# A change to a kernel

A Trainium2 kernel in Tile for eight cores. Each change is traced through the code before it is run; then its result is given, and at the end why.

## The inputs

From the reference program:

~~~python
D_MODEL = 1024
BATCH = 1
SEQ = 2048
DEPTH = 2
GRID_W = 64
CTX_LEN = 256
N_MIXERS = 2
N_A = (DEPTH + 1) // 2
N_B = DEPTH // 2
N_HEADS = 8
NOPE_DIM = 128
ROPE_DIM = 64
V_DIM = 128
Q_LORA = 384
KV_LORA = 256
ATTN_W = N_HEADS * V_DIM
MLA_IN = Q_LORA + KV_LORA + ROPE_DIM + ATTN_W
ROPE_BASE = 10000.0
Q_BLOCK = 128
CONV_W = D_MODEL
CONV_K = 31
CONV_PAD = CONV_K // 2
EPS = 1e-6
kernel_name = "hybrid_mla_conformer_prefix_dit"
_drawn_inputs = setup_float32
def setup_float32(seed: int = 0) -> dict:
    key = jax.random.key(0)
    ks = iter(jax.random.split(key, 32))
    f32 = jnp.float32
    def nrm(shape, scale):
        return jax.random.normal(next(ks), shape, f32) * scale
    d = D_MODEL
    return {
        "x": nrm((BATCH, SEQ, d), 1.0),
        "c": nrm((BATCH, d), 1.0),
        "ctx": nrm((BATCH, CTX_LEN, d), 1.0),
        "c_ctx": nrm((d,), 1.0),
        "w_mod": nrm((DEPTH, d, 3 * d), 0.3 * d ** -0.5),
        "b_mod": nrm((DEPTH, 3 * d), 0.01),
        "g_pre": 1.0 + nrm((DEPTH, d), 0.02),
        "g_post": 1.0 + nrm((DEPTH, d), 0.02),
        "mla_w_in": nrm((N_A, d, MLA_IN), d ** -0.5),
        "mla_g_q": 1.0 + nrm((N_A, Q_LORA), 0.02),
        "mla_w_uq": nrm((N_A, Q_LORA, N_HEADS * (NOPE_DIM + ROPE_DIM)), Q_LORA ** -0.5),
        "mla_g_kv": 1.0 + nrm((N_A, KV_LORA), 0.02),
        "mla_w_ukv": nrm((N_A, KV_LORA, N_HEADS * (NOPE_DIM + V_DIM)), KV_LORA ** -0.5),
        "mla_w_o": nrm((N_A, ATTN_W, d), ATTN_W ** -0.5),
        "cv_w_in": nrm((N_B, d, 3 * CONV_W), d ** -0.5),
        "cv_w_dw": nrm((N_B, CONV_K, 1, CONV_W), CONV_K ** -0.5),
        "cv_b_dw": nrm((N_B, CONV_W), 0.01),
        "cv_g_ln": 1.0 + nrm((N_B, CONV_W), 0.02),
        "cv_b_ln": nrm((N_B, CONV_W), 0.01),
        "cv_w_o": nrm((N_B, CONV_W, d), CONV_W ** -0.5),
    }
def setup_float32(seed=0):
    import zlib
    import numpy as np
    out = dict(_drawn_inputs(seed))
    spreads = {}
    factors = {'ctx': 5.01,
     'c_ctx': 3.106,
     'b_mod': 3.262,
     'g_pre': 8.0,
     'g_post': 8.0,
     'mla_g_q': 8.0,
     'mla_g_kv': 8.0,
     'cv_b_dw': 46.778,
     'cv_g_ln': 35.909,
     'cv_b_ln': 64.0}
    for name, (base, spread) in spreads.items():
        noise = np.random.default_rng([zlib.crc32(name.encode()), seed]).standard_normal(out[name].shape)
        drawn = base * np.exp(spread * noise) if base else spread * noise
        out[name] = __import__('jax').numpy.asarray(drawn.astype(out[name].dtype))
    for name, factor in factors.items():
        out[name] = (out[name] * factor).astype(out[name].dtype)
    return out
def setup_inputs():
    return {k: jnp.asarray(v).astype(jnp.bfloat16) for k, v in setup_float32(0).items()}
~~~

## The kernel

This version passes the check below. Parts that the changes do not touch are left out, as marked.

~~~python
import math
import numpy as np
import concourse.bass as bass
from concourse import mybir
ACT = mybir.ActivationFunctionType
ALU = mybir.AluOpType
AX = mybir.AxisListType
BF = mybir.dt.bfloat16
F16 = mybir.dt.float16
F32 = mybir.dt.float32
CORES = ("core_a", "core_b", "hbm")
GROUPS = [list(range(8))]
EPS = 1e-6
NT = 320
def input_shard_spec():
    return {
        "ctx": (None, CORES, None),
        "w_mod": (None, None, CORES),
        "b_mod": (None, CORES),
        "mla_w_uq": (None, None, CORES),
        "mla_w_ukv": (None, None, CORES),
    }
def _rope_tables():
    half = 32
    freqs = (1.0 / (10000.0 ** (np.arange(0, half, 2, dtype=np.float32) / half))).astype(np.float32)
    t = np.arange(2048)
    rows = (t // 64).astype(np.float32)
    cols = (t % 64).astype(np.float32)
    ar = rows[None, :] * freqs[:, None]
    ac = cols[None, :] * freqs[:, None]
    cos = np.concatenate([np.cos(ar), np.cos(ar), np.cos(ac), np.cos(ac)], 0)
    sin = np.concatenate([-np.sin(ar), np.sin(ar), -np.sin(ac), np.sin(ac)], 0)
    return np.concatenate([cos, sin], 0).astype(np.float16)
def kernel(tc, ins, outs):
    nc = tc.nc
    tq_np = _rope_tables()
    tk_np = np.zeros((8, 128, 288), np.float16)
    for r in range(8):
        tk_np[r, :, 0:256] = tq_np[:, 256 * r:256 * r + 256]
        tk_np[r, 0:64, 256:288] = 1.0
    mask_np = np.ones((8, 128, 32), np.float16)
    mask_np[0, :, 0:16] = 0.0
    mask_np[7, :, 16:32] = 0.0
    e_np = (np.arange(128)[:, None] % 64 == np.arange(128)[None, :] % 64).astype(np.float16)
    i32_np = (np.arange(128)[:, None] % 32 == np.arange(32)[None, :]).astype(np.float16)
    eye_np = np.eye(128, dtype=np.float16)
    tq_d = nc.inline_tensor(tq_np, name="ropeq")
    tk_d = nc.inline_tensor(tk_np, name="ropek")
    mask_d = nc.inline_tensor(mask_np, name="halomask")
    e_d = nc.inline_tensor(e_np, name="foldmat")
    i32_d = nc.inline_tensor(i32_np, name="eyestack")
    eye_d = nc.inline_tensor(eye_np, name="eye16")
    u_dram = nc.dram_tensor("u_scratch", [1024, 288], F16, kind="Internal")
    wd_dram = nc.dram_tensor("wd_scratch", [1024, 32], BF, kind="Internal")
    pool_cm = tc.sbuf_pool(name="sb", bufs=1)
    psum_cm = tc.psum_pool(name="ps", bufs=1)
    with pool_cm as sb, psum_cm as ps:
        cur = [0]
        def alloc(shape, dt, name, at=None):
            n = mybir.dt.size(dt)
            for s in shape[1:]:
                n *= s
            n = (n + 31) // 32 * 32
            if at is None:
                off = cur[0]
                cur[0] += n
            else:
                off = at[0]
                at[0] += n
            return sb.tile(shape, dt, name=name, offset=off)
        banks = [ps.tile([128, 512], F32, name=f"bank{i}") for i in range(8)]
        ident = alloc([128, 128], F16, "ident")
        identb = alloc([128, 128], BF, "identb")
        ones = alloc([128, 128], BF, "ones")
        emat = alloc([128, 128], F16, "emat")
        i32m = alloc([128, 32], F16, "i32m")
# ... lines 77 to 81 left out
        msend0 = alloc([128, 6], F32, "msend0")
        msend1 = alloc([128, 4], F32, "msend1")
        coef = alloc([128, 64], F32, "coef")
        gp1 = alloc([1, 1024], BF, "gp1")
        gg1bc = alloc([128, 1024], F16, "gg1bc")
        xT = alloc([128, 8, NT], BF, "xT")
        sg = alloc([128, 8, 288], F16, "sg")
        wo = alloc([128, 8, 1024], BF, "wo")
        cwo = alloc([128, 8, 1024], BF, "cwo")
        wc = alloc([128, 256, 32], F16, "wc")
        osend = alloc([128, 8, 288], F16, "osend")
        ot = alloc([128, 8, 288], F16, "ot")
        small = alloc([128, 64], F32, "small")
        r1 = [cur[0]]
        win = alloc([128, 8, 1728], BF, "win", r1)
        wm0 = alloc([128, 8, 384], BF, "wm0", r1)
        wm1 = alloc([128, 8, 384], BF, "wm1", r1)
        wkr = alloc([128, 8, 128], BF, "wkr", r1)
        r1_end = r1[0]
        r1b = [cur[0]]
        cwin = alloc([128, 8, 3072], BF, "cwin", r1b)
        r1_end = max(r1_end, r1b[0])
        r2_start = r1_end
        r2 = [r2_start]
        kvall = alloc([128, 3, 8, 288], F16, "kvall", r2)
        cqall = alloc([128, 3, 8, 256], F16, "cqall", r2)
        r2f = [r2[0]]
        xin = alloc([128, 3, 1024], BF, "xin", r2f)
        vrow = alloc([56, 128], BF, "vrow", r2f)
        xn = alloc([128, 3, 1024], F16, "xn", r2f)
        h = alloc([128, 8, NT], F16, "h", r2f)
        cvec = alloc([128, 2, 8], BF, "cvec", r2f)
        csil = alloc([128, 8, 2], F16, "csil", r2f)
        csig = alloc([128, 2, 8], F32, "csig", r2f)
        bmt = alloc([1, 2, 384], BF, "bmt", r2f)
        rs0 = alloc([128, NT], F16, "rs0", r2f)
        lnt = alloc([128, NT], F32, "lnt", r2f)
        lsq = alloc([128, 5, 288], BF, "lsq", r2f)
        rsq = alloc([128, 2, 288], F16, "rsq", r2f)
        kvsend = alloc([128, 3, 288], F16, "kvsend", r2f)
        cqsend = alloc([128, 3, 256], F16, "cqsend", r2f)
        tk = alloc([128, 288], F16, "tk", r2f)
        abk = alloc([128, 288], F16, "abk", r2f)
        gsig = alloc([128, 2, 288], F16, "gsig", r2f)
        wd = alloc([32, 1024], BF, "wd", r2f)
        wdT = alloc([128, 8, 32], BF, "wdT", r2f)
        wv = alloc([128, 8, 4, 8], BF, "wv", r2f)
        r2a = [r2f[0]]
        uq = alloc([128, 3, 256], BF, "uq", r2a)
        ukv = alloc([128, 2, 256], BF, "ukv", r2a)
        qn = alloc([128, 2048], F16, "qn", r2a)
        qr = alloc([128, 2048], F16, "qr", r2a)
        kn = alloc([128, 2304], F16, "kn", r2a)
        v = alloc([128, 18, 129], F16, "v", r2a)
        r2b = [r2[0]]
        tq = alloc([128, 2048], F16, "tq", r2a)
        ab = alloc([128, 512], F16, "ab", r2b)
        pt_ = [alloc([128, 2304], F16, f"p{i}", r2b) for i in range(2)]
        ptr = [alloc([128, 18, 128], F16, f"ptr{i}", r2b) for i in range(3)]
        on = [alloc([128, 128], F16, f"on{i}", r2b) for i in range(2)]
        mx = [alloc([128, 8], F32, f"mx{i}", r2b) for i in range(4)]
        r2c = [r2_start]
        og = alloc([128, 8, 288], F16, "og", r2c)
        yg = alloc([128, 8, 288], F16, "yg", r2c)
        ysq = alloc([128, 8, 288], BF, "ysq", r2c)
        x1 = alloc([128, 8, 288], F16, "x1", r2c)
        h1 = alloc([128, 8, 288], F16, "h1", r2c)
        rsy = alloc([128, 288], F16, "rsy", r2c)
        rs1 = alloc([128, 288], F16, "rs1", r2c)
# ... lines 151 to 166 left out
        outsb = alloc([128, 2, 1024], BF, "outsb", r2c)
        r2d = [r1[0] * 0 + cur[0]]
        every = alloc([128, 8, 2, 1024], BF, "every", r2d)
        E_ = mybir.EngineType
        order_cm = tc.manual_schedule(engines={E_.PE, E_.DVE, E_.Activation, E_.SP, E_.Pool})
        with order_cm:
            pid = nc.sync.partition_id()
            xd = ins["x"][0]
            nc.sync.dma_start(out=xin[:, 0, :], in_=xd[bass.ds(pid * 256, 128), :])
            nc.sync.dma_start(out=xin[:, 1, :], in_=xd[bass.ds(pid * 256 + 128, 128), :])
            nc.scalar.dma_start(out=cvec[:, 0, :], in_=ins["c"][0].rearrange("(p k) -> p k", p=128))
            nc.scalar.dma_start(out=cvec[:, 1, :], in_=ins["c_ctx"].rearrange("(p k) -> p k", p=128))
            nc.scalar.dma_start(out=xin[32:64, 2, :], in_=ins["ctx"][0])
            nc.sync.dma_start(out=xin[0:16, 2, :], in_=xd[bass.ds((pid * 256 + 2032) % 2048, 16), :])
            nc.sync.dma_start(out=xin[16:32, 2, :], in_=xd[bass.ds((pid * 256 + 256) % 2048, 16), :])
            nc.scalar.dma_start(out=wm0[:], in_=ins["w_mod"][0].rearrange("(p k) n -> p k n", p=128))
            nc.scalar.dma_start(out=ident[:], in_=eye_d[:, :])
            nc.scalar.dma_start(out=bmt[:], in_=ins["b_mod"][:, :].unsqueeze(0))
            nc.vector.memset(ones[:], 1.0)
            nc.vector.memset(eps[:], EPS)
            nc.vector.memset(small[:, 0:3], 1024.0)
            nc.gpsimd.memset(v[:, :, 128:129], 1.0)
            nc.gpsimd.memset(wdT[:], 0.0)
            nc.gpsimd.memset(osend[:, 0, 0:16], 0.0)
            nc.gpsimd.memset(osend[:, 7, 16:32], 0.0)
            w = ins["mla_w_in"][0].rearrange("(k p) n -> p k n", p=128)
            nc.sync.dma_start(out=vrow[0:8, :], in_=ins["g_pre"][0].rearrange("(k n) -> k n", n=128))
            nc.sync.dma_start(out=win[:, :, 0:704], in_=w[:, :, 0:704])
            for i, ap in enumerate([ins["g_pre"][1], ins["g_post"][0], ins["cv_b_dw"][0], ins["cv_g_ln"][0], ins["cv_b_ln"][0]]):
                nc.sync.dma_start(out=vrow[8 * i + 8:8 * i + 16, :], in_=ap.rearrange("(k n) -> k n", n=128))
            nc.sync.dma_start(out=vrow[48:51, :], in_=ins["mla_g_q"][0].rearrange("(k n) -> k n", n=128))
            nc.sync.dma_start(out=vrow[51:53, :], in_=ins["mla_g_kv"][0].rearrange("(k n) -> k n", n=128))
            nc.sync.dma_start(out=tk[:], in_=tk_d[bass.ds(pid, 1), :, :].rearrange("o p n -> p (o n)"))
            nc.sync.dma_start(out=emat[:], in_=e_d[:, :])
            nc.sync.dma_start(out=win[:, :, 704:1728], in_=w[:, :, 704:1728])
            nc.sync.dma_start(out=uq[:, :, 0:192], in_=ins["mla_w_uq"][0].rearrange("(k p) n -> p k n", p=128))
            nc.sync.dma_start(out=ukv[:], in_=ins["mla_w_ukv"][0].rearrange("(k p) n -> p k n", p=128))
            nc.scalar.activation(csil[:].rearrange("p k s -> p s k"), cvec[:], ACT.Silu)
            nc.scalar.preload_act_table_set("natural_log_exp_and_others")
            mps = banks[7]
            def modulation(l, wm, ns):
                for i in range(3):
                    o = mps[:, i * 2:i * 2 + ns]
                    for k in range(8):
                        nc.tensor.matmul(o, lhsT=wm[:, k, 128 * i:128 * i + 128], rhs=csil[:, k, 0:ns], start=k == 0, stop=False)
                    nc.tensor.matmul(o, lhsT=bmt[0:1, l, 128 * i:128 * i + 128], rhs=ones[0:1, 0:ns], start=False, stop=True)
            def gather(dst, src, pattern):
                with tc.collective(replica_groups=GROUPS, shared_outs=[dst], sems=1) as cc:
                    (recv,) = cc.sems
                    inc = cc.remote_dma_broadcast_einops(dst, src, remote_sem=recv, repeat=pattern)
                    cc.wait_inc(recv, inc, acquire=[dst])
            def rstd(out, src, tmp, n):
                nc.scalar.activation(tmp, src, ACT.Ln, bias=eps[0:tmp.shape[0], :], scale=1.0 / n)
                nc.scalar.activation(out, tmp, ACT.Exp, scale=-0.5)
            nc.scalar.activation(xn[:, 0, :].bitcast(BF), xin[:, 0, :], ACT.Square, accum_out=small[:, 0:1])
            nc.vector.tensor_copy(identb[:], ident[:])
            nc.vector.tensor_tensor_reduce(xn[:, 1, :].bitcast(BF), xin[:, 1, :], xin[:, 1, :], 1.0, 0.0, ALU.mult, ALU.add, small[:, 1:2])
            nc.scalar.activation(xn[0:64, 2, :].bitcast(BF), xin[0:64, 2, :], ACT.Square, accum_out=small[0:64, 2:3])
            rstd(small[:, 8:11], small[:, 0:3], small[:, 4:7], 1024)
            for t in range(3):
                np_ = 128 if t < 2 else 64
                nc.vector.tensor_scalar(xn[0:np_, t, :], xin[0:np_, t, :], small[0:np_, 8 + t:9 + t], None, op0=ALU.mult)
            modulation(0, wm0, 2)
            nc.vector.tensor_copy(msend0[:], mps[:, 0:6])
            gather(mall0[:], msend0[:], "R p f -> S p R f")
            vps = banks[6][:].bitcast(BF)
            nc.tensor.transpose(vps[:, 0:8], vrow[0:8, :], identb[0:8, 0:8])
            nc.vector.tensor_copy(vecs[:, 0:8], vps[:, 0:8])
            G_PRE0, G_PRE1, G_POST0, B_DW, G_LN, B_LN = (vecs[:, 8 * i:8 * i + 8] for i in range(6))
# ... lines 236 to 253 left out
            nc.vector.tensor_tensor(h[:, :, 0:32], h[:, :, 0:32], m0[:, 0:8, 0].unsqueeze(2).to_broadcast([128, 8, 32]), op=ALU.add)
            def rotate(eng, wt, s0, d0):
                src = wt[:, :, s0:s0 + 64].rearrange("p k (a b i) -> p k a b i", a=2, b=2)
                dst = wt[:, :, d0:d0 + 64].rearrange("p k (a b i) -> p k a b i", a=2, b=2)
                return src, dst
# ... lines 259 to 286 left out
            for j in range(3):
                for k in range(8):
                    nc.tensor.matmul(cqps[j], lhsT=win[:, k, 128 * j:128 * j + 128], rhs=h[:, k, 32:288], start=k == 0, stop=k == 7)
                nc.scalar.activation(lsq[:, 2 + j, 0:256], cqps[j], ACT.Square)
            sq_ = banks[3][:, 0:256]
            def gate_mm(m):
                gp = banks[4 + m % 4][:, 0:288]
                for k in range(8):
                    nc.tensor.matmul(gp, lhsT=win[:, k, 704 + 128 * m:832 + 128 * m], rhs=h[:, k, 0:288], start=k == 0, stop=k == 7)
                return gp
            def gate_act(m):
                nc.scalar.activation(sg[:, m, :], banks[4 + m % 4][:, 0:288], ACT.Silu)
            gate_mm(0)
            for j in range(3):
                nc.tensor.matmul(sq_, lhsT=ones[:], rhs=lsq[:, 2 + j, 0:256], start=j == 0, stop=j == 2)
# ... lines 302 to 313 left out
            nc.sync.dma_start(out=wm1[:], in_=ins["w_mod"][1].rearrange("(p k) n -> p k n", p=128))
            nc.sync.dma_start(out=wo[:], in_=ins["mla_w_o"][0].rearrange("(k p) n -> p k n", p=128))
            nc.sync.dma_start(out=i32m[:], in_=i32_d[:, :])
            nc.sync.dma_start(out=wd[0:31, :], in_=ins["cv_w_dw"][0, :, 0, :])
            nc.sync.dma_start(out=gp1[:], in_=ins["g_post"][1:2, :])
            nc.sync.dma_start(out=maskt[:], in_=mask_d[bass.ds(pid, 1), :, :].rearrange("o p n -> p (o n)"))
            for m in range(1, 4):
                gate_mm(m)
                gate_act(m - 1)
            for m in range(4, 8):
                gate_mm(m)
                gate_act(m - 1)
            gate_act(7)
            nc.scalar.preload_act_table_set("natural_log_exp_and_others")
            for t in range(3):
                np_ = 128 if t < 2 else 32
                xb = banks[t][:].bitcast(BF)
                for k in range(8):
                    nc.tensor.transpose(xb[:, k * np_:(k + 1) * np_], xin[0:np_, t, 128 * k:128 * k + 128], identb[0:np_, 0:np_])
                pv = xb[:, 0:8 * np_].rearrange("p (k n) -> p k n", k=8)
                if t < 2:
                    nc.vector.tensor_copy(xT[:, :, 32 + 128 * t:160 + 128 * t], pv)
                else:
                    nc.vector.tensor_copy(xT[:, :, 0:32], pv)
            nc.vector.tensor_tensor(gg0, m0[:, 16:24, 0], G_POST0, op=ALU.mult)
            SC = 1.0 / math.sqrt(192.0)
            kv_f = kvall[:].rearrange("p c r f -> p c (r f)")
            cq_f = cqall[:].rearrange("p c r f -> p c (r f)")
            kchunks = [(0, 512), (512, 512), (1024, 512), (1536, 512), (2048, 256)]
            for i, (c0, n) in enumerate(kchunks):
                bk = banks[i % 4][:, 0:n]
                for c in range(2):
                    nc.tensor.matmul(bk, lhsT=ukv[:, c, 0:128], rhs=kv_f[:, c, c0:c0 + n], start=c == 0, stop=c == 1)
                nc.scalar.copy(kn[:, c0:c0 + n], bk)
            for i in range(5):
                bk = banks[4 + i % 4]
                nt_ = 4 if i < 4 else 2
                for j in range(nt_):
                    t0 = (4 * i + j) * 128
                    for c in range(2):
                        nc.tensor.matmul(bk[:, 128 * j:128 * j + 128], lhsT=kv_f[:, c, t0:t0 + 128], rhs=ukv[:, c, 128:256], start=c == 0, stop=c == 1)
                nc.vector.tensor_copy(v[:, 4 * i:4 * i + nt_, 0:128], bk[:, 0:128 * nt_].rearrange("p (t n) -> p t n", n=128))
            nc.vector.tensor_scalar(tq[:], tq[:], SC, None, op0=ALU.mult)
            def queries(i, bks):
                c0 = 512 * i
                for c in range(3):
                    nc.tensor.matmul(bks[0][:], lhsT=uq[:, c, 0:128], rhs=cq_f[:, c, c0:c0 + 512], start=c == 0, stop=c == 2)
                nc.scalar.activation(qn[:, c0:c0 + 512], bks[0][:], ACT.Copy, scale=SC)
                for c in range(3):
                    nc.tensor.matmul(bks[1][:], lhsT=uq[:, c, 128:256], rhs=cq_f[:, c, c0:c0 + 512], start=c == 0, stop=c == 2)
                nc.vector.tensor_tensor(qr[:, c0:c0 + 512], bks[1][:], tq[:, c0:c0 + 512], op=ALU.mult)
            for i in range(4):
                queries(i, [banks[2 * i % 8], banks[(2 * i + 1) % 8]])
            kr = kv_f[:, 2, :]
            modulation(1, wm1, 1)
            nc.vector.tensor_copy(msend1[:, 0:3], mps[:, 0:6].rearrange("p (i s) -> p i s", s=2)[:, :, 0])
            nc.vector.memset(msend1[:, 3:4], 0.0)
            wps = banks[6][:].bitcast(BF)
            for m in range(8):
                nc.tensor.transpose(wps[:, m * 32:m * 32 + 31], wd[0:31, 128 * m:128 * m + 128], identb[0:31, 0:31])
            nc.vector.tensor_copy(wdT[:, :, 0:31], wps[:, 0:256].rearrange("p (m t) -> p m t", t=32)[:, :, 0:31])
            nc.gpsimd.dma_start(out=wd_dram[:, :].rearrange("(m p) t -> p m t", p=128), in_=wdT[:])
            for s in range(4):
                for g in range(4):
                    nc.gpsimd.dma_start(out=wv[32 * s:32 * s + 32, :, g, :], in_=wd_dram[:, 8 * s:8 * s + 8].rearrange("(m g c) j -> g c m j", g=4, c=32)[g])
            nc.gpsimd.tensor_tensor(
                wc[:],
                i32m[:].unsqueeze(1).to_broadcast([128, 256, 32]),
                wv[:].rearrange("p m g j -> p (m g j)").unsqueeze(2).to_broadcast([128, 256, 32]),
                op=ALU.mult,
            )
            cw = ins["cv_w_in"][0].rearrange("(k p) n -> p k n", p=128)
            obank = banks[7]
            otp = obank[:].bitcast(F16)[:, 512:640]
            ring = [0]
            def chunk(i, j, use):
                c0, n = kchunks[j]
                bk = banks[ring[0] % 7]
                ring[0] += 1
                use.append(bk)
                qs = slice(128 * i, 128 * i + 128)
                nc.tensor.matmul(bk[:, 0:n], lhsT=qn[:, qs], rhs=kn[:, c0:c0 + n], start=True, stop=False)
                nc.tensor.matmul(bk[:, 0:n], lhsT=qr[:, qs], rhs=kr[:, c0:c0 + n], start=False, stop=True)
                nc.vector.reduce_max(mx[i % 4][:, j:j + 1], bk[:, 0:n], axis=AX.X)
            def values(i, c_lo, c_hi):
                pt = ptr[i % 3]
                for c in range(c_lo, c_hi):
                    nc.tensor.matmul(obank[:, 0:129], lhsT=pt[:, c, :], rhs=v[:, c, :], start=c == 0, stop=c == 17)
                if c_hi == 18:
                    m = mx[i % 4]
                    nc.vector.reciprocal(m[:, 6:7], obank[:, 128:129])
                    nc.vector.tensor_scalar(on[i % 2][:], obank[:, 0:128], m[:, 6:7], None, op0=ALU.mult)
            def turn(t):
                nc.tensor.transpose(otp, on[t % 2][:], ident[:])
                r, o = t // 2, 32 + 128 * (t % 2)
                nc.vector.tensor_copy(osend[:, r, o:o + 128], otp)
                if t % 2 == 1 and r < 7:
                    nc.gpsimd.tensor_copy(osend[:, r + 1, 0:16], osend[:, r, 272:288])
                if t % 2 == 0 and r > 0:
                    nc.gpsimd.tensor_copy(osend[:, r - 1, 16:32], osend[:, r, 32:48])
            def head(i):
                use = []
                chunk(i, 0, use)
                chunk(i, 1, use)
                if i >= 4:
                    turn(i - 4)
                if i >= 3:
                    values(i - 3, 0, 9)
                chunk(i, 2, use)
                if i >= 3:
                    values(i - 3, 9, 18)
                chunk(i, 3, use)
                chunk(i, 4, use)
                m = mx[i % 4]
                nc.vector.tensor_reduce(m[:, 5:6], m[:, 0:5], AX.X, ALU.max, negate=True)
                return use
            def softmax(i, use):
                p = pt_[i % 2]
                for (c0, n), bk in zip(kchunks, use):
                    nc.scalar.activation(p[:, c0:c0 + n], bk[:, 0:n], ACT.Exp, bias=mx[i % 4][:, 5:6])
                if i < 15:
                    nc.sync.dma_start_transpose(out=ptr[i % 3][:], in_=p[:])
                    nc.sync.dma_start(out=cwin[:, i // 2, 1536 * (i % 2):1536 * (i % 2) + 1536], in_=cw[:, i // 2, 1536 * (i % 2):1536 * (i % 2) + 1536])
            for i in range(16):
                softmax(i, head(i))
            nc.sync.dma_start(out=cwin[:, 7, 1536:3072], in_=cw[:, 7, 1536:3072])
            nc.sync.dma_start(out=cwo[:], in_=ins["cv_w_o"][0].rearrange("(k p) n -> p k n", p=128))
            def flip(j):
                c0, n = kchunks[j]
                bk = banks[ring[0] % 7][:].bitcast(F16)
                ring[0] += 1
                for c in range(n // 128):
                    nc.tensor.transpose(bk[:, 128 * c:128 * c + 128], pt_[1][:, c0 + 128 * c:c0 + 128 * c + 128], ident[:])
                nc.vector.tensor_copy(ptr[15 % 3][:, c0 // 128:(c0 + n) // 128, :], bk[:, 0:n].rearrange("p (c q) -> p c q", q=128))
            turn(12)
            values(13, 0, 18)
            flip(0)
            flip(1)
            turn(13)
            flip(2)
            flip(3)
            flip(4)
            values(14, 0, 18)
            turn(14)
            values(15, 0, 18)
            turn(15)
        with tc.collective(replica_groups=GROUPS, shared_outs=[ot[:], mall1[:]], sems=2) as cc:
            ra, rb = cc.sems
            ia = cc.remote_dma_broadcast_einops(ot[:], osend[:], remote_sem=ra, rearrange="R p S f -> S p R f")
            ib = cc.remote_dma_broadcast_einops(mall1[:], msend1[:], remote_sem=rb, repeat="R p f -> S p R f")
            cc.wait_inc(ra, ia, acquire=[ot[:]])
            cc.wait_inc(rb, ib, acquire=[mall1[:]])
        nc.vector.tensor_tensor(og[:], ot[:], sg[:], op=ALU.mult)
        sy = banks[7][:, 0:288]
        for m in range(8):
            yp = banks[m % 4][:, 0:288]
            for k in range(8):
                nc.tensor.matmul(yp, lhsT=wo[:, k, 128 * m:128 * m + 128], rhs=og[:, k, :], start=k == 0, stop=k == 7)
            nc.scalar.activation(ysq[:, m, :], yp, ACT.Square)
            nc.vector.tensor_scalar(yg[:, m, :], yp, gg0[:, m:m + 1], None, op0=ALU.mult)
            nc.tensor.matmul(sy, lhsT=ones[:], rhs=ysq[:, m, :], start=m == 0, stop=m == 7)
        rstd(rsy[:], sy, lny[:], 1024)
# ... lines 476 to 489 left out
        nc.vector.tensor_tensor(h1[:, :, 0:32], h1[:, :, 0:32], maskt[:].unsqueeze(1).to_broadcast([128, 8, 32]), op=ALU.mult)
        def conv(m):
            for_m = u_dram[128 * m:128 * m + 128, :]
            nc.sync.dma_start(out=for_m, in_=usb[:, m, :])
            uu = ush[:, m % 2]
            for s in range(4):
                nc.sync.dma_start(out=uu[32 * s:32 * s + 32, :, 0:263], in_=for_m.rearrange("(g c) n -> c g n", c=32)[:, :, 8 * s + 1:8 * s + 264])
            cp = banks[6 + m % 2]
            for j in range(8):
                for g in range(4):
                    nc.tensor.matmul(cp[32 * g:32 * g + 32, 0:256], lhsT=wc[:, (m * 4 + g) * 8 + j, :], rhs=uu[:, g, j:j + 256], start=j == 0, stop=j == 7, tile_position=(0, 32 * g))
            nc.scalar.activation(cT[:, m, :], cp[:, 0:256], ACT.Identity, bias=B_DW[:, m:m + 1])
            nc.scalar.activation(csq[:, m, :], cp[:, 0:256], ACT.Square, bias=B_DW[:, m:m + 1])
        for m in range(8):
            b0 = banks[(m % 2) * 3][:, 0:288]
            b1 = banks[(m % 2) * 3 + 1][:, 0:288]
            b2 = banks[(m % 2) * 3 + 2][:, 0:256]
            for k in range(8):
                nc.tensor.matmul(b1, lhsT=cwin[:, k, 1024 + 128 * m:1152 + 128 * m], rhs=h1[:, k, :], start=k == 0, stop=k == 7)
            for k in range(8):
                nc.tensor.matmul(b0, lhsT=cwin[:, k, 128 * m:128 * m + 128], rhs=h1[:, k, :], start=k == 0, stop=k == 7)
            for k in range(8):
                nc.tensor.matmul(b2, lhsT=cwin[:, k, 2048 + 128 * m:2176 + 128 * m], rhs=h1[:, k, 32:288], start=k == 0, stop=k == 7)
            sgm = usig[:, m % 2, :]
            nc.scalar.activation(sgm, b1, ACT.Sigmoid)
            nc.vector.tensor_tensor(usb[:, m, 16:272], b0[:, 32:288], sgm[:, 32:288], op=ALU.mult)
            nc.vector.tensor_tensor(usb[:, m, 0:16], b0[:, 0:16], sgm[:, 0:16], op=ALU.mult)
            nc.vector.tensor_tensor(usb[:, m, 272:288], b0[:, 16:32], sgm[:, 16:32], op=ALU.mult)
            nc.scalar.activation(gs[:, m, :], b2, ACT.Sigmoid)
            nc.vector.tensor_tensor(gs[:, m, :], b2, gs[:, m, :], op=ALU.mult)
            conv(m)
        for t in range(2):
# ... lines 522 to 573 left out
~~~

## The check

Each version is built for the chip and then run in the instruction-level simulator with its race detector on. The run must end, and the outputs must be finite and agree with the reference within bounds. A version can fail by a data race, a semaphore race, a deadlock, NaN or inf, wrong values, a read of memory that it has not written, or a refusal by the build. The simulator fills memory that was never written with NaN and refuses most reads of bytes that still belong to an earlier tile. Tile gives a tile its slot at its first write; tiles of one tag take their slots in the order in which the code first writes them, while other ready work may be reordered; a deadlock over slots is found when the kernel is built.

## Change 1, to the kernel above

~~~diff
--- before.py
+++ after.py
@@ -44,7 +44,7 @@
     e_np = (np.arange(128)[:, None] % 64 == np.arange(128)[None, :] % 64).astype(np.float16)
     i32_np = (np.arange(128)[:, None] % 32 == np.arange(32)[None, :]).astype(np.float16)
     eye_np = np.eye(128, dtype=np.float16)
-    tq_d = nc.inline_tensor(tq_np, name="ropeq")
+    tq_d = nc.inline_tensor((tq_np.astype(np.float32) / math.sqrt(192.0)).astype(np.float16), name="ropeq")
     tk_d = nc.inline_tensor(tk_np, name="ropek")
     mask_d = nc.inline_tensor(mask_np, name="halomask")
     e_d = nc.inline_tensor(e_np, name="foldmat")
@@ -88,28 +88,36 @@
         sg = alloc([128, 8, 288], F16, "sg")
         wo = alloc([128, 8, 1024], BF, "wo")
         cwo = alloc([128, 8, 1024], BF, "cwo")
+        r_x = [cur[0] - 16384]
+        xin2 = alloc([128, 3, 1024], BF, "xin2", r_x)
         wc = alloc([128, 256, 32], F16, "wc")
         osend = alloc([128, 8, 288], F16, "osend")
         ot = alloc([128, 8, 288], F16, "ot")
         small = alloc([128, 64], F32, "small")
         r1 = [cur[0]]
-        win = alloc([128, 8, 1728], BF, "win", r1)
+        win = alloc([128, 8, 704], BF, "win", r1)
         wm0 = alloc([128, 8, 384], BF, "wm0", r1)
         wm1 = alloc([128, 8, 384], BF, "wm1", r1)
         wkr = alloc([128, 8, 128], BF, "wkr", r1)
-        r1_end = r1[0]
         r1b = [cur[0]]
-        cwin = alloc([128, 8, 3072], BF, "cwin", r1b)
-        r1_end = max(r1_end, r1b[0])
+        cwin = alloc([128, 8, 2048], BF, "cwin", r1b)
+        r1g = [max(r1[0], r1b[0])]
+        r1h = [r1g[0]]
+        wing = alloc([128, 8, 1024], BF, "wing", r1g)
+        cwing = alloc([128, 8, 1024], BF, "cwing", r1h)
+        r1_end = r1g[0]
         r2_start = r1_end
         r2 = [r2_start]
         kvall = alloc([128, 3, 8, 288], F16, "kvall", r2)
         cqall = alloc([128, 3, 8, 256], F16, "cqall", r2)
+        h = alloc([128, 8, NT], F16, "h", r2)
+        wd = alloc([32, 1024], BF, "wd", r2)
+        wdT = alloc([128, 8, 32], BF, "wdT", r2)
+        wv = alloc([128, 8, 4, 8], BF, "wv", r2)
         r2f = [r2[0]]
         xin = alloc([128, 3, 1024], BF, "xin", r2f)
         vrow = alloc([56, 128], BF, "vrow", r2f)
         xn = alloc([128, 3, 1024], F16, "xn", r2f)
-        h = alloc([128, 8, NT], F16, "h", r2f)
         cvec = alloc([128, 2, 8], BF, "cvec", r2f)
         csil = alloc([128, 8, 2], F16, "csil", r2f)
         csig = alloc([128, 2, 8], F32, "csig", r2f)
@@ -122,24 +130,20 @@
         cqsend = alloc([128, 3, 256], F16, "cqsend", r2f)
         tk = alloc([128, 288], F16, "tk", r2f)
         abk = alloc([128, 288], F16, "abk", r2f)
-        gsig = alloc([128, 2, 288], F16, "gsig", r2f)
-        wd = alloc([32, 1024], BF, "wd", r2f)
-        wdT = alloc([128, 8, 32], BF, "wdT", r2f)
-        wv = alloc([128, 8, 4, 8], BF, "wv", r2f)
-        r2a = [r2f[0]]
+        r2b = [r2[0]]
+        ab = alloc([128, 512], F16, "ab", r2b)
+        pt_ = [alloc([128, 2304], F16, f"p{i}", r2b) for i in range(2)]
+        ptr = [alloc([128, 18, 128], F16, f"ptr{i}", r2b) for i in range(3)]
+        on = [alloc([128, 128], F16, f"on{i}", r2b) for i in range(2)]
+        mx = [alloc([128, 8], F32, f"mx{i}", r2b) for i in range(4)]
+        r2a = [max(r2f[0], r2b[0])]
         uq = alloc([128, 3, 256], BF, "uq", r2a)
         ukv = alloc([128, 2, 256], BF, "ukv", r2a)
         qn = alloc([128, 2048], F16, "qn", r2a)
         qr = alloc([128, 2048], F16, "qr", r2a)
         kn = alloc([128, 2304], F16, "kn", r2a)
         v = alloc([128, 18, 129], F16, "v", r2a)
-        r2b = [r2[0]]
         tq = alloc([128, 2048], F16, "tq", r2a)
-        ab = alloc([128, 512], F16, "ab", r2b)
-        pt_ = [alloc([128, 2304], F16, f"p{i}", r2b) for i in range(2)]
-        ptr = [alloc([128, 18, 128], F16, f"ptr{i}", r2b) for i in range(3)]
-        on = [alloc([128, 128], F16, f"on{i}", r2b) for i in range(2)]
-        mx = [alloc([128, 8], F32, f"mx{i}", r2b) for i in range(4)]
         r2c = [r2_start]
         og = alloc([128, 8, 288], F16, "og", r2c)
         yg = alloc([128, 8, 288], F16, "yg", r2c)
@@ -172,33 +176,34 @@
         with order_cm:
             pid = nc.sync.partition_id()
             xd = ins["x"][0]
+            nc.scalar.preload_act_table_set("silu_and_others")
             nc.sync.dma_start(out=xin[:, 0, :], in_=xd[bass.ds(pid * 256, 128), :])
             nc.sync.dma_start(out=xin[:, 1, :], in_=xd[bass.ds(pid * 256 + 128, 128), :])
             nc.scalar.dma_start(out=cvec[:, 0, :], in_=ins["c"][0].rearrange("(p k) -> p k", p=128))
             nc.scalar.dma_start(out=cvec[:, 1, :], in_=ins["c_ctx"].rearrange("(p k) -> p k", p=128))
             nc.scalar.dma_start(out=xin[32:64, 2, :], in_=ins["ctx"][0])
+            nc.sync.dma_start(out=wm0[:], in_=ins["w_mod"][0].rearrange("(p k) n -> p k n", p=128))
             nc.sync.dma_start(out=xin[0:16, 2, :], in_=xd[bass.ds((pid * 256 + 2032) % 2048, 16), :])
             nc.sync.dma_start(out=xin[16:32, 2, :], in_=xd[bass.ds((pid * 256 + 256) % 2048, 16), :])
-            nc.scalar.dma_start(out=wm0[:], in_=ins["w_mod"][0].rearrange("(p k) n -> p k n", p=128))
             nc.scalar.dma_start(out=ident[:], in_=eye_d[:, :])
-            nc.scalar.dma_start(out=bmt[:], in_=ins["b_mod"][:, :].unsqueeze(0))
+            nc.gpsimd.dma_start(out=vrow[0:8, :], in_=ins["g_pre"][0].rearrange("(k n) -> k n", n=128))
+            nc.gpsimd.dma_start(out=bmt[:], in_=ins["b_mod"][:, :].unsqueeze(0))
+            for i, ap in enumerate([ins["g_pre"][1], ins["g_post"][0], ins["cv_b_dw"][0], ins["cv_g_ln"][0], ins["cv_b_ln"][0]]):
+                nc.gpsimd.dma_start(out=vrow[8 * i + 8:8 * i + 16, :], in_=ap.rearrange("(k n) -> k n", n=128))
+            nc.gpsimd.dma_start(out=vrow[48:51, :], in_=ins["mla_g_q"][0].rearrange("(k n) -> k n", n=128))
+            nc.gpsimd.dma_start(out=vrow[51:53, :], in_=ins["mla_g_kv"][0].rearrange("(k n) -> k n", n=128))
             nc.vector.memset(ones[:], 1.0)
             nc.vector.memset(eps[:], EPS)
             nc.vector.memset(small[:, 0:3], 1024.0)
-            nc.gpsimd.memset(v[:, :, 128:129], 1.0)
-            nc.gpsimd.memset(wdT[:], 0.0)
-            nc.gpsimd.memset(osend[:, 0, 0:16], 0.0)
-            nc.gpsimd.memset(osend[:, 7, 16:32], 0.0)
+            nc.vector.memset(v[:, :, 128:129], 1.0)
+            nc.vector.memset(wdT[:], 0.0)
+            nc.vector.memset(osend[:, 0, 0:16], 0.0)
+            nc.vector.memset(osend[:, 7, 16:32], 0.0)
             w = ins["mla_w_in"][0].rearrange("(k p) n -> p k n", p=128)
-            nc.sync.dma_start(out=vrow[0:8, :], in_=ins["g_pre"][0].rearrange("(k n) -> k n", n=128))
-            nc.sync.dma_start(out=win[:, :, 0:704], in_=w[:, :, 0:704])
-            for i, ap in enumerate([ins["g_pre"][1], ins["g_post"][0], ins["cv_b_dw"][0], ins["cv_g_ln"][0], ins["cv_b_ln"][0]]):
-                nc.sync.dma_start(out=vrow[8 * i + 8:8 * i + 16, :], in_=ap.rearrange("(k n) -> k n", n=128))
-            nc.sync.dma_start(out=vrow[48:51, :], in_=ins["mla_g_q"][0].rearrange("(k n) -> k n", n=128))
-            nc.sync.dma_start(out=vrow[51:53, :], in_=ins["mla_g_kv"][0].rearrange("(k n) -> k n", n=128))
+            nc.sync.dma_start(out=win[:], in_=w[:, :, 0:704])
             nc.sync.dma_start(out=tk[:], in_=tk_d[bass.ds(pid, 1), :, :].rearrange("o p n -> p (o n)"))
             nc.sync.dma_start(out=emat[:], in_=e_d[:, :])
-            nc.sync.dma_start(out=win[:, :, 704:1728], in_=w[:, :, 704:1728])
+            nc.sync.dma_start(out=wing[:], in_=w[:, :, 704:1728])
             nc.sync.dma_start(out=uq[:, :, 0:192], in_=ins["mla_w_uq"][0].rearrange("(k p) n -> p k n", p=128))
             nc.sync.dma_start(out=ukv[:], in_=ins["mla_w_ukv"][0].rearrange("(k p) n -> p k n", p=128))
             nc.scalar.activation(csil[:].rearrange("p k s -> p s k"), cvec[:], ACT.Silu)
@@ -223,11 +228,11 @@
             nc.vector.tensor_tensor_reduce(xn[:, 1, :].bitcast(BF), xin[:, 1, :], xin[:, 1, :], 1.0, 0.0, ALU.mult, ALU.add, small[:, 1:2])
             nc.scalar.activation(xn[0:64, 2, :].bitcast(BF), xin[0:64, 2, :], ACT.Square, accum_out=small[0:64, 2:3])
             rstd(small[:, 8:11], small[:, 0:3], small[:, 4:7], 1024)
+            modulation(0, wm0, 2)
+            nc.vector.tensor_copy(msend0[:], mps[:, 0:6])
             for t in range(3):
                 np_ = 128 if t < 2 else 64
                 nc.vector.tensor_scalar(xn[0:np_, t, :], xin[0:np_, t, :], small[0:np_, 8 + t:9 + t], None, op0=ALU.mult)
-            modulation(0, wm0, 2)
-            nc.vector.tensor_copy(msend0[:], mps[:, 0:6])
             gather(mall0[:], msend0[:], "R p f -> S p R f")
             vps = banks[6][:].bitcast(BF)
             nc.tensor.transpose(vps[:, 0:8], vrow[0:8, :], identb[0:8, 0:8])
@@ -292,7 +297,7 @@
             def gate_mm(m):
                 gp = banks[4 + m % 4][:, 0:288]
                 for k in range(8):
-                    nc.tensor.matmul(gp, lhsT=win[:, k, 704 + 128 * m:832 + 128 * m], rhs=h[:, k, 0:288], start=k == 0, stop=k == 7)
+                    nc.tensor.matmul(gp, lhsT=wing[:, k, 128 * m:128 * m + 128], rhs=h[:, k, 0:288], start=k == 0, stop=k == 7)
                 return gp
             def gate_act(m):
                 nc.scalar.activation(sg[:, m, :], banks[4 + m % 4][:, 0:288], ACT.Silu)
@@ -320,21 +325,8 @@
             for m in range(1, 4):
                 gate_mm(m)
                 gate_act(m - 1)
-            for m in range(4, 8):
-                gate_mm(m)
-                gate_act(m - 1)
-            gate_act(7)
+            gate_act(3)
             nc.scalar.preload_act_table_set("natural_log_exp_and_others")
-            for t in range(3):
-                np_ = 128 if t < 2 else 32
-                xb = banks[t][:].bitcast(BF)
-                for k in range(8):
-                    nc.tensor.transpose(xb[:, k * np_:(k + 1) * np_], xin[0:np_, t, 128 * k:128 * k + 128], identb[0:np_, 0:np_])
-                pv = xb[:, 0:8 * np_].rearrange("p (k n) -> p k n", k=8)
-                if t < 2:
-                    nc.vector.tensor_copy(xT[:, :, 32 + 128 * t:160 + 128 * t], pv)
-                else:
-                    nc.vector.tensor_copy(xT[:, :, 0:32], pv)
             nc.vector.tensor_tensor(gg0, m0[:, 16:24, 0], G_POST0, op=ALU.mult)
             SC = 1.0 / math.sqrt(192.0)
             kv_f = kvall[:].rearrange("p c r f -> p c (r f)")
@@ -353,7 +345,6 @@
                     for c in range(2):
                         nc.tensor.matmul(bk[:, 128 * j:128 * j + 128], lhsT=kv_f[:, c, t0:t0 + 128], rhs=ukv[:, c, 128:256], start=c == 0, stop=c == 1)
                 nc.vector.tensor_copy(v[:, 4 * i:4 * i + nt_, 0:128], bk[:, 0:128 * nt_].rearrange("p (t n) -> p t n", n=128))
-            nc.vector.tensor_scalar(tq[:], tq[:], SC, None, op0=ALU.mult)
             def queries(i, bks):
                 c0 = 512 * i
                 for c in range(3):
@@ -362,26 +353,8 @@
                 for c in range(3):
                     nc.tensor.matmul(bks[1][:], lhsT=uq[:, c, 128:256], rhs=cq_f[:, c, c0:c0 + 512], start=c == 0, stop=c == 2)
                 nc.vector.tensor_tensor(qr[:, c0:c0 + 512], bks[1][:], tq[:, c0:c0 + 512], op=ALU.mult)
-            for i in range(4):
-                queries(i, [banks[2 * i % 8], banks[(2 * i + 1) % 8]])
+            queries(0, [banks[5], banks[6]])
             kr = kv_f[:, 2, :]
-            modulation(1, wm1, 1)
-            nc.vector.tensor_copy(msend1[:, 0:3], mps[:, 0:6].rearrange("p (i s) -> p i s", s=2)[:, :, 0])
-            nc.vector.memset(msend1[:, 3:4], 0.0)
-            wps = banks[6][:].bitcast(BF)
-            for m in range(8):
-                nc.tensor.transpose(wps[:, m * 32:m * 32 + 31], wd[0:31, 128 * m:128 * m + 128], identb[0:31, 0:31])
-            nc.vector.tensor_copy(wdT[:, :, 0:31], wps[:, 0:256].rearrange("p (m t) -> p m t", t=32)[:, :, 0:31])
-            nc.gpsimd.dma_start(out=wd_dram[:, :].rearrange("(m p) t -> p m t", p=128), in_=wdT[:])
-            for s in range(4):
-                for g in range(4):
-                    nc.gpsimd.dma_start(out=wv[32 * s:32 * s + 32, :, g, :], in_=wd_dram[:, 8 * s:8 * s + 8].rearrange("(m g c) j -> g c m j", g=4, c=32)[g])
-            nc.gpsimd.tensor_tensor(
-                wc[:],
-                i32m[:].unsqueeze(1).to_broadcast([128, 256, 32]),
-                wv[:].rearrange("p m g j -> p (m g j)").unsqueeze(2).to_broadcast([128, 256, 32]),
-                op=ALU.mult,
-            )
             cw = ins["cv_w_in"][0].rearrange("(k p) n -> p k n", p=128)
             obank = banks[7]
             otp = obank[:].bitcast(F16)[:, 512:640]
@@ -401,6 +374,7 @@
                     nc.tensor.matmul(obank[:, 0:129], lhsT=pt[:, c, :], rhs=v[:, c, :], start=c == 0, stop=c == 17)
                 if c_hi == 18:
                     m = mx[i % 4]
+                    m = mx[i % 4]
                     nc.vector.reciprocal(m[:, 6:7], obank[:, 128:129])
                     nc.vector.tensor_scalar(on[i % 2][:], obank[:, 0:128], m[:, 6:7], None, op0=ALU.mult)
             def turn(t):
@@ -415,8 +389,6 @@
                 use = []
                 chunk(i, 0, use)
                 chunk(i, 1, use)
-                if i >= 4:
-                    turn(i - 4)
                 if i >= 3:
                     values(i - 3, 0, 9)
                 chunk(i, 2, use)
@@ -426,6 +398,8 @@
                 chunk(i, 4, use)
                 m = mx[i % 4]
                 nc.vector.tensor_reduce(m[:, 5:6], m[:, 0:5], AX.X, ALU.max, negate=True)
+                if i >= 3:
+                    turn(i - 3)
                 return use
             def softmax(i, use):
                 p = pt_[i % 2]
@@ -433,11 +407,39 @@
                     nc.scalar.activation(p[:, c0:c0 + n], bk[:, 0:n], ACT.Exp, bias=mx[i % 4][:, 5:6])
                 if i < 15:
                     nc.sync.dma_start_transpose(out=ptr[i % 3][:], in_=p[:])
-                    nc.sync.dma_start(out=cwin[:, i // 2, 1536 * (i % 2):1536 * (i % 2) + 1536], in_=cw[:, i // 2, 1536 * (i % 2):1536 * (i % 2) + 1536])
+                    nc.sync.dma_start(out=cwin[:, i // 2, 1024 * (i % 2):1024 * (i % 2) + 1024], in_=cw[:, i // 2, 1024 * (i % 2):1024 * (i % 2) + 1024])
+            def ring_pair():
+                ring[0] += 2
+                return [banks[(ring[0] - 2) % 7], banks[(ring[0] - 1) % 7]]
+            def side_work():
+                modulation(1, wm1, 1)
+                nc.vector.tensor_copy(msend1[:, 0:3], mps[:, 0:6].rearrange("p (i s) -> p i s", s=2)[:, :, 0])
+                nc.vector.memset(msend1[:, 3:4], 0.0)
+                wps = obank[:].bitcast(BF)
+                for m in range(8):
+                    nc.tensor.transpose(wps[:, m * 32:m * 32 + 31], wd[0:31, 128 * m:128 * m + 128], identb[0:31, 0:31])
+                nc.vector.tensor_copy(wdT[:, :, 0:31], wps[:, 0:256].rearrange("p (m t) -> p m t", t=32)[:, :, 0:31])
+                nc.gpsimd.dma_start(out=wd_dram[:, :].rearrange("(m p) t -> p m t", p=128), in_=wdT[:])
+                for s in range(4):
+                    for g in range(4):
+                        nc.gpsimd.dma_start(out=wv[32 * s:32 * s + 32, :, g, :], in_=wd_dram[:, 8 * s:8 * s + 8].rearrange("(m g c) j -> g c m j", g=4, c=32)[g])
+                nc.gpsimd.tensor_tensor(
+                    wc[:],
+                    i32m[:].unsqueeze(1).to_broadcast([128, 256, 32]),
+                    wv[:].rearrange("p m g j -> p (m g j)").unsqueeze(2).to_broadcast([128, 256, 32]),
+                    op=ALU.mult,
+                )
             for i in range(16):
-                softmax(i, head(i))
-            nc.sync.dma_start(out=cwin[:, 7, 1536:3072], in_=cw[:, 7, 1536:3072])
-            nc.sync.dma_start(out=cwo[:], in_=ins["cv_w_o"][0].rearrange("(k p) n -> p k n", p=128))
+                use = head(i)
+                if i < 3:
+                    queries(i + 1, ring_pair())
+                if i == 1:
+                    side_work()
+                softmax(i, use)
+            nc.sync.dma_start(out=cwin[:, 7, 1024:2048], in_=cw[:, 7, 1024:2048])
+            nc.sync.dma_start(out=xin2[:, 0:2, :], in_=xd[bass.ds(pid * 256, 256), :].rearrange("(t p) n -> p t n", p=128))
+            nc.sync.dma_start(out=xin2[0:16, 2, :], in_=xd[bass.ds((pid * 256 + 2032) % 2048, 16), :])
+            nc.sync.dma_start(out=xin2[16:32, 2, :], in_=xd[bass.ds((pid * 256 + 256) % 2048, 16), :])
             def flip(j):
                 c0, n = kchunks[j]
                 bk = banks[ring[0] % 7][:].bitcast(F16)
@@ -445,24 +447,48 @@
                 for c in range(n // 128):
                     nc.tensor.transpose(bk[:, 128 * c:128 * c + 128], pt_[1][:, c0 + 128 * c:c0 + 128 * c + 128], ident[:])
                 nc.vector.tensor_copy(ptr[15 % 3][:, c0 // 128:(c0 + n) // 128, :], bk[:, 0:n].rearrange("p (c q) -> p c q", q=128))
-            turn(12)
+            def gate_late(m):
+                gp = banks[ring[0] % 7][:, 0:288]
+                ring[0] += 1
+                for k in range(8):
+                    nc.tensor.matmul(gp, lhsT=wing[:, k, 128 * m:128 * m + 128], rhs=h[:, k, 0:288], start=k == 0, stop=k == 7)
+                nc.scalar.activation(sg[:, m, :], gp, ACT.Silu)
             values(13, 0, 18)
             flip(0)
+            turn(13)
             flip(1)
-            turn(13)
+            gate_late(4)
             flip(2)
             flip(3)
             flip(4)
             values(14, 0, 18)
             turn(14)
             values(15, 0, 18)
+            gate_late(5)
             turn(15)
+            gate_late(6)
+            gate_late(7)
+            nc.scalar.preload_act_table_set("natural_log_exp_and_others")
+            for t in range(3):
+                np_ = 128 if t < 2 else 32
+                xb = banks[t][:].bitcast(BF)
+                for k in range(8):
+                    nc.tensor.transpose(xb[:, k * np_:(k + 1) * np_], xin2[0:np_, t, 128 * k:128 * k + 128], identb[0:np_, 0:np_])
+                pv = xb[:, 0:8 * np_].rearrange("p (k n) -> p k n", k=8)
+                if t < 2:
+                    nc.vector.tensor_copy(xT[:, :, 32 + 128 * t:160 + 128 * t], pv)
+                else:
+                    nc.vector.tensor_copy(xT[:, :, 0:32], pv)
         with tc.collective(replica_groups=GROUPS, shared_outs=[ot[:], mall1[:]], sems=2) as cc:
             ra, rb = cc.sems
             ia = cc.remote_dma_broadcast_einops(ot[:], osend[:], remote_sem=ra, rearrange="R p S f -> S p R f")
             ib = cc.remote_dma_broadcast_einops(mall1[:], msend1[:], remote_sem=rb, repeat="R p f -> S p R f")
             cc.wait_inc(ra, ia, acquire=[ot[:]])
             cc.wait_inc(rb, ib, acquire=[mall1[:]])
+        nc.gpsimd.memset(cwing[0:1, 0, 0:1], 0.0)
+        nc.gpsimd.memset(cwo[0:1, 0, 0:1], 0.0)
+        nc.sync.dma_start(out=cwing[:], in_=cw[:, :, 2048:3072])
+        nc.sync.dma_start(out=cwo[:], in_=ins["cv_w_o"][0].rearrange("(k p) n -> p k n", p=128))
         nc.vector.tensor_tensor(og[:], ot[:], sg[:], op=ALU.mult)
         sy = banks[7][:, 0:288]
         for m in range(8):
@@ -509,7 +535,7 @@
             for k in range(8):
                 nc.tensor.matmul(b0, lhsT=cwin[:, k, 128 * m:128 * m + 128], rhs=h1[:, k, :], start=k == 0, stop=k == 7)
             for k in range(8):
-                nc.tensor.matmul(b2, lhsT=cwin[:, k, 2048 + 128 * m:2176 + 128 * m], rhs=h1[:, k, 32:288], start=k == 0, stop=k == 7)
+                nc.tensor.matmul(b2, lhsT=cwing[:, k, 128 * m:128 * m + 128], rhs=h1[:, k, 32:288], start=k == 0, stop=k == 7)
             sgm = usig[:, m % 2, :]
             nc.scalar.activation(sgm, b1, ACT.Sigmoid)
             nc.vector.tensor_tensor(usb[:, m, 16:272], b0[:, 32:288], sgm[:, 32:288], op=ALU.mult)
~~~

### Trace

1. Hunks in order.
- `tq_d` holds the table divided by sqrt(192).
- Allocations: `xin2` (6144 B) lies over `cwo`. `win` shrinks to 704 columns and `cwin` to 2048; `wing` and `cwing` share one place. `h`, `wd`, `wdT`, `wv` move into `r2`. `gsig` goes. `r2a` starts at max(r2f, r2b).
- Loads: a table preload; `wm0` on SP; `bmt` and `vrow` on Pool; four memsets on DVE.
- `modulation(0)` and the `msend0` copy precede the `xn` scaling.
- `gate_mm` reads `wing`. Gates 4 to 7, the `xT` transposes, queries 1 to 3, modulation 1 and the `wc` work move later. The `tq` scaling goes.
- `turn(i - 3)` ends each head. `cwin` loads in 1024-column pieces.
- After the collective: two one-element memsets, then the `cwing` and `cwo` loads. `b2` reads `cwing`.

2. Table scale. `tq_np.astype(np.float32) / math.sqrt(192.0)` goes to fp16 once; before, DVE multiplied `tq` by SC. `tk_np` copies the unscaled `tq_np`. `qr` is the product of `bks[1]` and `tq`, and `qn` keeps `scale=SC`. Both halves carry SC exactly once.

3. Space. r1 before: max(27648+6144+6144+2048, 49152) = 49152. Now 32768 + 16384 = 49152. In r2, 5120+2048+512+512 = 8192 moves ahead of r2f. r2f is then xin 6144, vrow 256, xn 6144, cvec 32, csil 32, csig 64, bmt 1536, rs0 640, lnt 1280, lsq 2880, rsq 1152, kvsend 1728, cqsend 1536, tk 576, abk 576 = 24576. r2b is 1024 + 9216 + 13824 + 512 + 128 = 24704. r2a begins at 8192 + 24704 = 32896, where it began at 33920 before. The total does not grow.

4. Which moved readers now follow a writer of the same bytes? Offsets in r2f: csil 12576 to 12608, bmt 12672 to 14208. In r2b: ab to 1024, p0 to 5632, p1 to 10240, ptr0 10240 to 14848. `side_work` runs at i = 1 and its `modulation(1, wm1, 1)` reads `csil[:, k, 0:ns]` and `bmt[0:1, l, ...]`. At i = 0 the code has already written `dma_start_transpose(out=ptr[i % 3][:], ...)`, which is ptr0 and covers both. Likewise `cwin[:, 0, 0:1024]` is written at i = 0 while `wm1` (17408 to 23552 of r1) lies under cwin and is still to be read.

5. Does that clobber csil? These are separate tiles with separate handles. A tile gets its place at its first write, and the release of an earlier tile depends on all its accessors, modulation 1 included. By that rule the ptr0 transpose waits on SP until PE has finished modulation 1. The cwin load of i = 0 follows it on SP and waits for wm1 too.

6. Is that wait a cycle? Before modulation 1, PE runs head 0, queries 1, head 1 and queries 2. Banks: head 0 takes 0 to 4, the pair takes 5 and 6, ring is 7, head 1 takes 0 to 4 again. Those need the exps of softmax 0, on ACT, which write p0 over xin, and xin's printed readers are done by the `xn` scaling. `wm1`, `wd` and `i32m` were loaded on SP earlier. Nothing up to modulation 1 needs ptr0 or cwin; `values(0)` comes at head 3, and p0 is rewritten at softmax 2. If each engine keeps only its own order, the chain ends. If `manual_schedule` allocated strictly in whole-program order, the first ptr0 write would wait for a later instruction. The printed lines do not settle this; it stays the open risk.

7. The other side-work tiles: wd, wdT and wv now sit in r2, clear of r2b; only r2c, written after the collective, covers them. `wps` is `obank`; the transposes reuse bank 7 after the `msend1` copy has read it, a same-bank dependency that is tracked. `values` first uses bank 7 at i = 3.

8. Queries. Head i needs columns 128i; heads 0 to 3 use queries(0), heads 4 to 7 queries(1), issued at i = 0. The last, queries(3), is issued at i = 2 and needed at head 12. Ring after three rounds is 21, so head 3 starts at bank 0 again. ACT runs the qn copy before the exps of the same trip; its PE inputs do not depend on those exps.

9. Turns. Head 3: `values(0)` writes `on[0]`, then `turn(0)` reads it. Head 15: values 12, turn 12. Tail: values 13, turn 13, values 14, turn 14, values 15, turn 15. All sixteen occur once. mx: head i+1 rewrites mx[(i-3)%4] after `values(i-3)` used it. The repeated `m = mx[i % 4]` is inert. flip writes ptr0 after values 12 read it.

10. Late gates. `h` in r2 is untouched until og. gate 4 to 7 use ring banks; `sg[:, 4..7]` are written before `og` reads `sg`. Silu follows every Exp of the loop; the ScalarE page of the Trainium skill says the compiler back end places a table load before an activation that needs one. Whether `silu_and_others` is an accepted set name the Trainium skill does not say.

11. `xin2`. SP loads rows 0 to 255 as (t p), then 16 + 16 halo rows at t = 2, the same rows as xin had; the transposes read [0:128] for t = 0, 1 and [0:32] for t = 2, all written. `cwo` is first written by the Pool memset after the collective, so it waits for the xin2 transposes; the full load overwrites that element. The same holds for `cwing` over `wing` after gate 7.

12. Convolution weights. i = 0 loads k = 0, columns 0 to 1023; i = 7 loads k = 3, 1024 to 2047; i = 14 loads k = 7, 0 to 1023; the extra line fills 1024 to 2047. `b1` reaches 1024 + 896 + 128 = 2048. `cwing` holds 2048 to 3071 and `b2` indexes it from 0. All bytes are covered.

13. Front loads. `vrow` and `bmt` on Pool are plain same-dtype copies. DVE memsets of v, wdT and osend write SBUF. The DMA page's accumulate or cast limits are not touched. Whether omitted lines still name `gsig` cannot be seen.

14. Weighing. No certain fault was met. The riskiest access is the csil and bmt read in `modulation(1, wm1, 1)` after the ptr0 write in code order; it is closed by the release of a tile depending on all its accessors, with no cycle on PE, ACT or SP. Should that wait not be made, the forecast would turn to a refused read or a slot deadlock. A pass is the likelier outcome.

Verdict before the run: it passes the check (chance of passing: 62 in 100).

### Result

The version passed the check.

## Why change 1 passed

A near version deadlocked:

~~~text
concourse.bass_interp.DeadlockException: Deadlock detected!
Tile cwing_138 (needed by I-1421, InstMemset from kernel.py::486) is waiting for a slot of tag 'offset=107264 bytes=16384 bufs=1 align_bytes=32' of pool 'sb' (bufs=1); all of that tag's slots are held by wing_137.
Tile mx0_175 (needed by I-529, InstTensorReduce from kernel.py::370) is waiting for a slot of tag 'offset=182528 bytes=32 bufs=1 align_bytes=32' of pool 'sb' (bufs=1); live tiles on the bytes of that tag's free slots: uq_160.
If the tiles on a line above must be live at the same time, raise bufs= for their tag or give some of them another tag.
[cut]
~~~

From that version to this one:

~~~diff
--- before.py
+++ after.py
@@ -131,5 +131,11 @@
         tk = alloc([128, 288], F16, "tk", r2f)
         abk = alloc([128, 288], F16, "abk", r2f)
-        r2a = [r2f[0]]
+        r2b = [r2[0]]
+        ab = alloc([128, 512], F16, "ab", r2b)
+        pt_ = [alloc([128, 2304], F16, f"p{i}", r2b) for i in range(2)]
+        ptr = [alloc([128, 18, 128], F16, f"ptr{i}", r2b) for i in range(3)]
+        on = [alloc([128, 128], F16, f"on{i}", r2b) for i in range(2)]
+        mx = [alloc([128, 8], F32, f"mx{i}", r2b) for i in range(4)]
+        r2a = [max(r2f[0], r2b[0])]
         uq = alloc([128, 3, 256], BF, "uq", r2a)
         ukv = alloc([128, 2, 256], BF, "ukv", r2a)
@@ -138,11 +144,5 @@
         kn = alloc([128, 2304], F16, "kn", r2a)
         v = alloc([128, 18, 129], F16, "v", r2a)
-        r2b = [r2[0]]
         tq = alloc([128, 2048], F16, "tq", r2a)
-        ab = alloc([128, 512], F16, "ab", r2b)
-        pt_ = [alloc([128, 2304], F16, f"p{i}", r2b) for i in range(2)]
-        ptr = [alloc([128, 18, 128], F16, f"ptr{i}", r2b) for i in range(3)]
-        on = [alloc([128, 128], F16, f"on{i}", r2b) for i in range(2)]
-        mx = [alloc([128, 8], F32, f"mx{i}", r2b) for i in range(4)]
         r2c = [r2_start]
         og = alloc([128, 8, 288], F16, "og", r2c)
@@ -375,5 +375,7 @@
                 if c_hi == 18:
                     m = mx[i % 4]
-                    nc.vector.tensor_scalar(on[i % 2][:], obank[:, 0:128], obank[:, 128:129], None, op0=ALU.divide)
+                    m = mx[i % 4]
+                    nc.vector.reciprocal(m[:, 6:7], obank[:, 128:129])
+                    nc.vector.tensor_scalar(on[i % 2][:], obank[:, 0:128], m[:, 6:7], None, op0=ALU.mult)
             def turn(t):
                 nc.tensor.transpose(otp, on[t % 2][:], ident[:])
~~~

The easiest break was `mx` lying on `uq`. From the start of `r2f`, `r2f` sums to 24576 bytes and `r2b` to 1024 + 9216 + 13824 + 512 + 128 = 24704. The four `mx` tiles take the last 128.

In the near version `r2a = [r2f[0]]` put `uq` at 24576, exactly where `mx0` begins. The message agrees: `mx0_175` waits at offset 182528 and the live tile on those bytes is `uq_160`.

By the code, the cycle is as follows. `mx0` is first written in head 0 by `reduce_max` in `chunk`: the message names line 370, and the last hunk of the diff puts `if c_hi == 18:` at 375, five lines below it. `uq` is read until `queries(3)`, issued at i = 2. Before that, head 1 needs banks 0 to 4 again, which softmax 0 must read with bias `mx[i % 4][:, 5:6]`. DVE waits for PE, PE for ACT, and ACT for DVE. `cwing` waiting for `wing` is likely a consequence: the late gates are never reached.

Here `r2a = [max(r2f[0], r2b[0])]` starts `uq` at 24704, past `mx`. The other hunk, a reciprocal in place of the divide, moves no tile. The deciding rule, from the message and the slot rule under the check, is that a tile's first write waits for live tiles on its bytes. The kernel before the change kept the places apart because its `r2f` ended at 33920.

`ptr0` over `csil` and `bmt` also waits, but on SP, for modulation 1, which needs nothing from `ptr0`.

The trace in hindsight. The decisive numbers stand in step 3: 24576 and 24704, with `r2a` at 32896. It used them only as a space total. The trace never names `mx` over `uq`, and step 14 ranks `csil` and `bmt` as the riskiest. Steps 4 to 6 trace that overlap correctly. 

The pass settles step 6's doubt (no cycle came from `ptr0` or `cwin`) and step 10's (the build accepted `silu_and_others`). Step 7's claim that `r2c` covers `wd`, `wdT` and `wv` rests on left-out lines: the printed `r2c` tiles before the gap reach 24192, below 26112 where `h` begins. Step 13 marks the unseen `gsig` use itself. The pass settles nothing about a chip.

To carry over. When readers such as `queries` move past the first write of tiles in an overlapping region, compare both regions' byte ends and check whether the last reader of the old tile depends on that first write.
